# Transformer block with attention, a product-key expert layer and two layer norms

A Trainium2 kernel in Tile, and a series of changes to it. Each change is traced through the code, then its result is given.

The kernel runs the attention half first, leaving its result in `acc`, then normalises it, transposes it into `hhl`, projects queries and picks the top 16 expert pairs per head. A planning loop with the clocks `tP`, `tV` and `tG` emits gate products, top-k work, embedding gates and the first 24 `u` blocks side by side; inside `tc.manual_schedule()` each engine then runs its instructions in the order the code emits them. The last loop alternates `u` blocks and `v` steps for 224 tokens, with small follow-up work deferred through `slots`, while 32 tokens take their experts by indirect gathers into `rows`. Weights stream through `raw`, `hi` and `lo` tiles in a `Queue`. Tile inserts the semaphores, so a wait can point to a later instruction only through a tile slot whose holder is still to be accessed.

## The inputs

The reference program's inputs, by name, type and shape:

~~~text
x: float32 [1, 256, 2048]
p: float32 [1, 1, 256, 256]
positions: int32 [1, 256]
w_in: float32 [1, 2048, 4168]
b_forget: float32 [1, 8]
g_q_norm: float32 [1, 512]
w_uq: float32 [1, 512, 1536]
g_kv_norm: float32 [1, 512]
w_ukv: float32 [1, 512, 2048]
w_out: float32 [1, 2048, 2048]
ln1_g: float32 [1, 2048]
ln1_b: float32 [1, 2048]
peer_wq: float32 [1, 2048, 1024]
peer_keys1: float32 [1, 8, 128, 64]
peer_keys2: float32 [1, 8, 128, 64]
peer_u: float32 [1, 16384, 2048]
peer_v: float32 [1, 16384, 2048]
ple_wgate: float32 [1, 2048, 2048]
ple_wproj: float32 [1, 256, 2048]
ln2_g: float32 [1, 2048]
ln2_b: float32 [1, 2048]
~~~

## The kernel

This version passes the check below. Parts that the changes do not touch are left out, as marked.

~~~python
import itertools
from contextlib import ExitStack
import numpy as np
import concourse.bass as bass
import concourse.tile as tile
from concourse import mybir
from concourse._compat import with_exitstack
F32 = mybir.dt.float32
F32R = mybir.dt.float32r
BF16 = mybir.dt.bfloat16
F16 = mybir.dt.float16
I32 = mybir.dt.int32
U32 = mybir.dt.uint32
AF = mybir.ActivationFunctionType
OP = mybir.AluOpType
AX = mybir.AxisListType
P = 128
T = 256
D = 2048
KT = D // P
NH = 8
NK = 128
TOPK = 16
ALPHA = 2.0 ** 0.25
EPS = 1e-6
NEG = -1e30
OFF_CQ, OFF_CKV, OFF_KR, OFF_FQ, OFF_FK, OFF_FV, OFF_FF, IN_W = 0, 512, 1024, 1088, 2112, 3136, 4160, 4168
CC = {}
# ... lines 29 to 34 left out
CW = _n
CK = CC["swap"][0]
TS = 32
TD = T - TS
NQ = P // TS
CB = 8
@with_exitstack
def block_kernel(ctx: ExitStack, tc: tile.TileContext, xT, xn, cst, pos, wz, wkf, wfv, wuq, wuk, wuv, wo, wq, wg, wp,
                 pT, keysT, lnrows, ut, vt, un, vn, out):
    nc = tc.nc
    V, S, G, PE = nc.vector, nc.scalar, nc.gpsimd, nc.tensor
    keep = ctx.enter_context(tc.tile_pool(name="keep", bufs=1))
    stream = ctx.enter_context(tc.tile_pool(name="stream", bufs=1))
    psum = ctx.enter_context(tc.tile_pool(name="psum", bufs=1, space=bass.MemoryType.PSUM))
    phA = ctx.enter_context(ExitStack())
    psA = phA.enter_context(tc.tile_pool(name="psA", bufs=1, space=bass.MemoryType.PSUM))
    dram = ctx.enter_context(tc.tile_pool(name="dram", bufs=1, space=bass.MemoryType.DRAM))
    def bank(tag, name):
        return (psA if tag == "A" else psum).tile([P, 512], F32, name=name, tag=tag,
                                                  bufs={"A": 4, "B": 2, "C": 2}[tag])
    def load(src, w=2048, parts=1):
        r = stream.tile([P, w], F32, name="raw", tag="raw", bufs=3)
        for i in range(parts):
            c = slice(i * w // parts, (i + 1) * w // parts)
            nc.sync.dma_start(r[:, c], src[:, c])
        return r
    def split(src, lo_eng=None, w=1024, to=None):
        hi, lo = to or (stream.tile([P, w], F32R, name=n, tag=n, bufs=5) for n in ("hi", "lo"))
        S.copy(hi, src)
        (lo_eng or V).tensor_tensor(lo, src, hi.bitcast(F32), op=OP.subtract)
        return hi, lo
    def pieces(src, lo_eng=None, parts=1):
        r = load(src, parts=parts)
        for i in range(2):
            yield split(r[:, i * 1024:(i + 1) * 1024], lo_eng[i] if isinstance(lo_eng, tuple) else lo_eng)
    def b8(name, shape, dt=F32):
        return keep.tile(shape, dt, name=name, tag="b8", bufs=4)
    cs = keep.tile([P, CK], F32, name="cs")
    def cc(name, p0=0, p1=P):
        a, b = CC[name]
        return cs[p0:p1, a:b] if b <= CK else cs1[p0:p1, a - CK:b - CK]
    ident = cc("ident")
    iota = cc("iota")
    identb = keep.tile([P, P], BF16, name="identb")
    maskb = keep.tile([P, P], BF16, name="maskb")
    acc = keep.tile([P, 2, D], F32, name="acc", tag="acc")
    NHL = [keep.tile([P, KT, 2, T], F32R, name="hl", tag="hl")]
    ph1 = ctx.enter_context(ExitStack())
    p1 = ph1.enter_context(tc.tile_pool(name="p1", bufs=1))
    cs1 = p1.tile([P, CW - CK], F32, name="cs1")
    def mm3(ps, whi, wlo, mov, first, last):
        PE.matmul(ps, whi, mov, start=first, stop=False)
        PE.matmul(ps[:, :T], wlo, mov[:, 0], start=False, stop=last)
    def fold(dst, ps, m=P, name="fold"):
        t = stream.tile([P, T], F32, name=name, tag="fold", bufs=4)
        S.copy(t[:m], ps[:m, T:])
        V.tensor_tensor(dst, ps[:m, :T], t[:m], op=OP.add)
    def zsteps(src, dst, mov):
        ps = bank("A", "zps")
        k = 0
        for hi, lo in pieces(src, (V, G)):
            for j in range(8):
                c = slice(j * P, (j + 1) * P)
                mm3(ps, hi[:, c], lo[:, c], mov[:, k], k == 0, k == KT - 1)
                k += 1
            if k == KT:
                fold(dst, ps)
            yield
    xhl = NHL[0]
    WARM = 9
    def natural(psl, sts, hi, lo, first, last, n=512):
        nk = len(sts)
        for t in range(2):
            ts = slice(t * P, (t + 1) * P)
            for j in range(nk):
                c = slice(j * n, (j + 1) * n)
                st = sts[j]
                PE.matmul(psl[t], st[:, 0, ts], hi[:, c], start=first and j == 0, stop=False)
                PE.matmul(psl[t], st[:, 0, ts], lo[:, c], start=False, stop=False)
                PE.matmul(psl[t], st[:, 1, ts], hi[:, c], start=False, stop=last and j == nk - 1)
    def head_tile(name):
        return p1.tile([P, T], F32, name=name, tag="heads", bufs=17)
# ... lines 117 to 134 left out
    zero = p1.tile([P, 512], BF16, name="zero", tag="heads", bufs=17)
# ... lines 136 to 141 left out
    for g in range(4):
        w = slice(g * 288, (g + 1) * 288)
        nc.sync.dma_start(kfr[:, w], wkf[:, w])
        khi, klo = (p1.tile([P, 512], F32R, name="kfw", tag="oT", bufs=12)[:, :288] for _ in range(2))
# ... lines 146 to 168 left out
    posi = p1.tile([P, T], I32, name="posi", tag="heads", bufs=17)
# ... lines 170 to 172 left out
    cosT = p1.tile([P, T], F32, name="cosT")
    sinT = p1.tile([P, T], F32, name="sinT")
    V.tensor_copy(ang, posi)
    V.tensor_scalar(ang, ang, cc("freq"), None, op0=OP.mult)
    MAGIC = 12582912.0
# ... lines 178 to 184 left out
    PI = 3.1415925
# ... lines 186 to 191 left out
    def rope(dst, lhs_plain, lhs_swap, src):
        a = bank("C", "rp")
        if lhs_plain is not None:
            PE.matmul(a[:, :T], lhs_plain, src, start=True, stop=True)
        PE.matmul(a[:, T:], lhs_swap, src, start=True, stop=True)
        t = head_tile("rtmp")
        V.tensor_tensor(t, a[:, T:], sinT, op=OP.mult)
        V.tensor_tensor(dst, src if lhs_plain is None else a[:, :T], cosT, op=OP.mult)
        V.tensor_tensor(dst, dst, t, op=OP.add)
    kr = p1.tile([P, T], F32, name="kr")
    rope(kr, cc("dup", 0, 64), cc("dupswap", 0, 64), kf[0:64])
    F0, F1 = 64, 72
    fg = p1.tile([P, 4, T], F32, name="fg")
# ... lines 205 to 215 left out
    negF = p1.tile([P, T], BF16, name="negF")
    fmid = p1.tile([P, 2 * T], BF16, name="fmid", tag="heads", bufs=17)[:, :T]
    fsel = p1.tile([P, NH], BF16, name="fsel")
# ... lines 219 to 254 left out
    Fq = p1.tile([P, 2, NH], F32, name="Fq")
# ... lines 256 to 264 left out
    def attend(h, qT, kT, extra, scale, fcol, v, outs):
        sps = bank("B", "sps")
        pr = p1.tile([P, 384], F32, name="pr", bufs=2)
        st = p1.tile([P, 2, 4], F32, name="st", bufs=2)
# ... lines 269 to 291 left out
        pt = p1.tile([P, 384], F32, name="pt", bufs=2)
# ... lines 293 to 297 left out
        o = p1.tile([P, 2, T], F32R, name="oT", bufs=12)
# ... lines 299 to 318 left out
    def up_blocks(srcs, mov, dsts):
        i = 0
        for src in srcs:
            for hi, lo in pieces(src):
                for b in range(2):
                    ps = bank("A", "zps")
                    for k in range(4):
                        c = slice((b * 4 + k) * P, (b * 4 + k + 1) * P)
                        mm3(ps, hi[:, c], lo[:, c], mov[:, k], k == 0, k == 3)
                    fold(dsts[i], ps)
                    i += 1
# ... lines 330 to 334 left out
    for i in range(4):
        d_ = head_tile("qrr")
        rope(d_, None, cc("swap"), qr_raw[i])
        qr.append(d_)
    vm = b8("vals", [P, 2, NH * P])
    for _ in value_steps(vm, [[wuv[c]] for c in range(2)], lambda i: [ckv[:, 2 * i + j] for j in range(2)]):
# ... lines 341 to 343 left out
    def wout_part(c, ktg0, heads, first):
# ... lines 345 to 350 left out
        for t in range(2):
            a = acc[:, t, c * 512:(c + 1) * 512]
            if first:
                V.scalar_tensor_tensor(a, a, ALPHA, psl[t], op0=OP.mult, op1=OP.add)
            else:
                V.tensor_tensor(a, a, psl[t], op=OP.add)
    o_mla = []
# ... lines 358 to 372 left out
    st1 = keep.tile([P, 2, 4, 6], F32, name="st1")
    for c in range(4):
        wout_part(c, 0, o_mla, False)
        for t in range(2):
            V.bn_stats(st1[:, t, c], acc[:, t, c * 512:(c + 1) * 512])
    class Queue:
        AHEAD = 3
        def __init__(self, items):
            self.items, self.raws, self.ready = items, [], []
            self.used = 0
        def advance(self, halves, eng=None):
            halves = min(halves, 2 * len(self.items))
            while len(self.raws) < min((halves + 1) // 2 + 2, len(self.items)):
                self.raws.append(load(self.items[len(self.raws)][0]))
            while len(self.ready) < halves:
                n = len(self.ready)
                i = n % 2
                self.ready.append(split(self.raws[n // 2][:, i * 1024:(i + 1) * 1024],
                                        eng or self.items[n // 2][1][i]))
        def get(self, ahead=AHEAD):
            self.advance(self.used + 1 + ahead)
            self.used += 1
            return self.ready[self.used - 1]
    TG = 32
    TB = 8
    NU, PRE = 24, 5
    NC = NK // CB
    order = [("u", b) for b in range(NU, NU + PRE)]
    for i in range(NK):
        order += [("v", i)] + [("u", NU + PRE + i)] * (NU + PRE + i < NK)
    queue = Queue([(wp[i], (G, G)) for i in range(2)] + [(wq[h], (G if h == 2 else V, G)) for h in range(NH)]
                  + [(wg[i], (G, G)) for i in range(16)] + [(ut[b], (G, G)) for b in range(NU)]
                  + [((ut if w == "u" else vt)[i], (V, V)) for w, i in order])
    phl = stream.tile([P, 2, 2, T], F32R, name="phl", tag="hi", bufs=5)
    praw = load(pT, 512).rearrange("p (k t) -> p k t", k=2)
    S.copy(phl[:, :, 0], praw)
    V.tensor_tensor(phl[:, :, 1], praw, phl[:, :, 0].bitcast(F32), op=OP.subtract)
    queue.advance(3)
    ph1.close()
    p2 = ctx.enter_context(tc.tile_pool(name="p2", bufs=1))
    phg = ctx.enter_context(ExitStack())
    pg = phg.enter_context(tc.tile_pool(name="pg", bufs=1))
    in_order = ctx.enter_context(ExitStack())
    in_order.enter_context(tc.manual_schedule())
    def c1(name, shape, dt=F32):
        return p2.tile(shape, dt, name=name, tag="c1", bufs=NU + PRE)
    def tk(name, shape, dt=F32):
        return pg.tile(shape, dt, name=name, tag="tk", bufs=4)
    def small(name, shape, dt=F32):
        return pg.tile(shape, dt, name=name, tag=name, bufs=2)
    def c8(name, shape, dt=F32):
        return pg.tile(shape, dt, name=name, tag="c8", bufs=2)
    def c4(name, shape, dt=F32):
        return pg.tile(shape, dt, name=name, tag="c4", bufs=2)
    mvs = {}
    def ln_stats(stt, t, name, meanwhile=None):
        mv = mvs[t] = keep.tile([P, 2], F32, name=name + "mv", bufs=2)
        V.bn_aggr(mv, stt[:, t])
        V.tensor_scalar(mv[:, 1:2], mv[:, 1:2], EPS, None, op0=OP.add)
        S.activation(mv[:, 1:2], mv[:, 1:2], AF.Sqrt)
        if meanwhile:
            meanwhile()
        V.reciprocal(mv[:, 1:2], mv[:, 1:2])
    pp = [b8("pp", [P, D]) for _ in range(2)]
    def project(c):
        psl = [bank("A", "nat") for _ in range(2)]
        hi, lo = queue.get()
        natural(psl, [phl[:, j] for j in range(2)], hi, lo, True, True)
        for t in range(2):
            S.copy(pp[t][:, c * 512:(c + 1) * 512], psl[t])
    lnr = [c8("row", [P, D]) for _ in range(2)]
    for i in range(2):
        for c in range(0, D, T):
            nc.sync.dma_start(lnr[i][:, c:c + T], bass.AP(tensor=lnrows.tensor, offset=lnrows.offset + i * D + c,
                                                          ap=[[0, P], [1, T]]))
    for t in range(2):
        ln_stats(st1, t, "a")
    for c in range(4):
        for t in range(2):
            a = acc[:, t, c * 512:(c + 1) * 512]
            V.tensor_scalar(a, a, mvs[t][:, 0:1], mvs[t][:, 1:2], op0=OP.subtract, op1=OP.mult)
    for c in range(3):
        project(c)
    hhl = keep.tile([P, KT, 2, T], F32R, name="hl", tag="hl")
    hts = {}
    def transpose_h(k):
        hp = bank("B" if k % 2 else "C", "hp")
        for t in range(2):
            PE.transpose(hp[:, t * P:(t + 1) * P], acc[:, t, k * P:(k + 1) * P], ident)
        ht = stream.tile([P, T], F32, name="ht", tag="fold", bufs=4)
        V.tensor_scalar(ht, hp[:, :T], cc("l1g")[:, k:k + 1], cc("l1b")[:, k:k + 1], op0=OP.mult, op1=OP.add)
        S.copy(hhl[:, k, 0], ht)
        hts[k] = ht
    def rest_h(k):
        V.tensor_tensor(hhl[:, k, 1], hts.pop(k), hhl[:, k, 0].bitcast(F32), op=OP.subtract)
    ky = c4("ky", [P, NH, P])
    nc.sync.dma_start(ky, keysT.rearrange("p (h n) -> p h n", h=NH))
    sc = [b8("sc", [P, NH, T]) for _ in range(2)]
    qh = {}
    ADV = {4: 1, 9: 2}
    PK = 2
    NR = (1, 3, 5)
    def query_steps(heads):
        ps = [bank("A", "zps") for _ in heads]
        w = {}
        for k in range(KT):
            if k % 8 == 0 and len(heads) == 1:
                w[0, k // 8] = queue.get()
            elif k == 0:
                for i in range(len(heads)):
                    for g in range(2):
                        w[i, g] = queue.get(0)
            elif k in ADV:
                queue.advance(queue.used + ADV[k])
            c = slice(k % 8 * P, (k % 8 + 1) * P)
            for i in range(len(heads)):
                hi, lo = w[i, k // 8]
                mm3(ps[i], hi[:, c], lo[:, c], hhl[:, k], k == 0, k == KT - 1)
            yield
        for i, h in enumerate(heads):
            qh[h] = stream.tile([P, T], F32, name="pq", tag="fold", bufs=4)
            fold(qh[h], ps[i])
    def scores(h):
        for i in range(2):
            sp = bank("BC"[i], "rsps")
            for t in range(2):
                PE.matmul(sp[:, t * P:(t + 1) * P], qh[h][i * 64:(i + 1) * 64, t * P:(t + 1) * P],
                          ky[i * 64:(i + 1) * 64, h], start=True, stop=True)
            for t in range(2):
                S.copy(sc[t][:, h, i * P:(i + 1) * P], sp[:, t * P:(t + 1) * P])
    def norm_rows(c):
        cs_ = slice(c * T, (c + 1) * T)
        for i, op in enumerate((OP.mult, OP.add)):
            for t in range(2):
                G.tensor_tensor(acc[:, t, cs_], acc[:, t, cs_], lnr[i][:, cs_], op=op)
    def top16(chains):
        for vals, idx, src, tmp in chains:
            V.max(vals[:, 0:8], src)
        for vals, idx, src, tmp in chains:
            V.max_index(idx[:, 0:8], vals[:, 0:8], src)
        for vals, idx, src, tmp in chains:
            V.match_replace(tmp, vals[:, 0:8], src, -3e38)
        for vals, idx, src, tmp in chains:
            V.max(vals[:, 8:16], tmp)
        for vals, idx, src, tmp in chains:
            V.max_index(idx[:, 8:16], vals[:, 8:16], tmp)
    tops = []
    for t in range(2):
        tv = pg.tile([P, 2, 3 * P], F32, name="tv", tag="tv", bufs=2)
        tops.append((tv[:, 0, :2 * P].rearrange("p (h i k) -> p h i k", h=NH, i=2),
                     tv[:, 1, :2 * P].bitcast(U32).rearrange("p (h i k) -> p h i k", h=NH, i=2),
                     tv[:, 0, 2 * P:].rearrange("p (h k) -> p h k", h=NH),
                     tv[:, 1, 2 * P:].bitcast(U32).rearrange("p (h k) -> p h k", h=NH)))
    scratch = {}
    def topk_halves(t, h0):
        hv, hi_, _, _ = tops[t]
        tmp = scratch[t, h0] = [tk("ttmp", [P, 2 * P]) for _ in range(2)]
        top16([(hv[:, h0 + j, i], hi_[:, h0 + j, i], sc[t][:, h0 + j, i * P:(i + 1) * P],
                tmp[j][:, i * P:(i + 1) * P]) for j in range(2) for i in range(2)])
    def topk_sums(t, h0):
        hv, _, cv, ci = tops[t]
        tmp, cand = scratch.pop((t, h0)), [tk("cand", [P, 2 * P]) for _ in range(2)]
        for j in range(2):
            V.tensor_tensor(cand[j].rearrange("p (a b) -> p a b", a=TOPK),
                            hv[:, h0 + j, 0][:, :, None].to_broadcast([P, TOPK, TOPK]),
                            hv[:, h0 + j, 1][:, None, :].to_broadcast([P, TOPK, TOPK]), op=OP.add)
        top16([(cv[:, h0 + j], ci[:, h0 + j], cand[j], tmp[j]) for j in range(2)])
    GSCALE = 2.0 ** 15
    gst, sel = {}, {}
    def gates_start(t):
        hv, hi_, cv, ci = tops[t]
        hf = tk("hf", [P, NH, 2, TOPK, 2], F16)
        cab = tk("cab", [P, 2, NH * TOPK], U32)
        cf = tk("cf", [P, 2, NH * TOPK], F16)
        V.tensor_copy(hf, hi_[:, :, :, :, None].to_broadcast([P, NH, 2, TOPK, 2]))
        civ = ci.rearrange("p h k -> p (h k)")
        V.tensor_scalar(cab[:, 0], civ, 4, None, op0=OP.arith_shift_right)
        V.tensor_scalar(cab[:, 1], civ, 15, None, op0=OP.bitwise_and)
        V.tensor_copy(cf, cab)
        ge = small("ge", [P, NH, TOPK])
        V.tensor_tensor(ge, cv, cv[:, :, 0:1].to_broadcast([P, NH, TOPK]), op=OP.subtract)
        gst[t] = hf, cf, ge, small("gi", [P, 2, P]), small("gg", [P, P])
    def gates_index(t, i):
        hf, cf, _, gi, _ = gst[t]
        sh = [P, NH * TOPK // 2, TOPK, 2]
        oh = c4("oh", sh, F16)
        V.tensor_tensor(oh, cf[:, i].rearrange("p (a b) -> p a b", b=2)[:, :, None, :].to_broadcast(sh),
                        iotx[:, None].to_broadcast(sh), op=OP.is_equal)
        ov = oh.rearrange("p (h a) x b -> p h a (x b)", h=NH)
        V.tensor_tensor(ov, ov, hf[:, :, i].rearrange("p h x b -> p h (x b)")[:, :, None, :].to_broadcast(
            [P, NH, TOPK // 2, 2 * TOPK]), op=OP.mult)
        V.tensor_reduce(gi[:, i].rearrange("p (a b) -> p a b", b=2), oh.rearrange("p a x b -> p a b x"),
                        axis=AX.X, op=OP.add)
    def gates_exp(t):
        S.activation(gst[t][2], gst[t][2], AF.Exp)
    def gates_norm(t):
        ge, gg = gst[t][2], gst[t][4]
        gs = small("gs", [P, NH])
        V.tensor_reduce(gs, ge, axis=AX.X, op=OP.add)
        V.reciprocal(gs, gs)
        V.tensor_tensor(gg.rearrange("p (h k) -> p h k", h=NH), ge,
                        gs[:, :, None].to_broadcast([P, NH, TOPK]), op=OP.mult)
    def gates_turn(t):
        gi, gg = gst[t][3], gst[t][4]
        gp = bank("C", "gp")
        for i in range(3):
            PE.transpose(gp[:, i * P:(i + 1) * P], gi[:, i] if i < 2 else gg, ident)
        gt = pg.tile([P, 4, P], F16, name="gt", tag="gt", bufs=2)
        gr = small("gr", [P, P])
        S.copy(gt[:, 0:2], gp[:, :256].rearrange("p (i t) -> p i t", i=2))
        S.mul(gr, gp[:, 256:384], GSCALE)
        sel[t] = gt, gr
    def gates_split(t):
        gt, gr = sel[t]
        V.tensor_copy(gt[:, 2], gr)
        V.tensor_tensor(gt[:, 3], gr, gt[:, 2], op=OP.subtract)
    sgs = {}
    def embed(c):
        for t in range(2):
            cs_ = slice(c * 512, (c + 1) * 512)
            V.tensor_tensor(pp[t][:, cs_], pp[t][:, cs_], sgs[c, t], op=OP.mult)
            V.scalar_tensor_tensor(acc[:, t, cs_], acc[:, t, cs_], ALPHA, pp[t][:, cs_], op0=OP.mult, op1=OP.add)
    gel, acts = {}, {}
    def uprod(ps, hi, lo, k):
        for w, m in ((hi, 0), (hi, 1), (lo, 0)):
            PE.matmul(ps[:, :TD], w, hhl[:, k, m, :TD], start=k == 0 and w is hi and m == 0,
                      stop=k == KT - 1 and w is lo)
    def uhalves():
        for b in range(NU):
            ups = bank("B", "ups")
            for g in range(2):
                hi, lo = queue.get()
                for j in range(8):
# ... lines 606 to 608 left out
                    if k == KT - 1:
                        gel[b] = c1("uga", [P, TD])
                        S.activation(gel[b], ups[:, :TD], AF.Gelu)
                    yield
    ND = TD // TG
    gd = dram.tile([ND, P, NK, TG], F32, name="gd")
    iot = pg.tile([P, P, 2], F16, name="iot")
    iotx = iot[:, :TOPK]
    onehot, gsbs = {}, {}
    def gate_onehots(b):
        tok = b * TB
        (gt, _), tl = sel[tok // P], tok % P
        o = c8("onehot", [P, 4, TB // 2, P, 2], F16)
        def rows(i, n):
            return gt[:, i:i + n, tl:tl + TB].rearrange("p i (a b) -> p i a b", b=2)
        for i in range(2):
            V.tensor_tensor(o[:, i], iot[:, None].to_broadcast([P, TB // 2, P, 2]),
                            rows(i, 1)[:, 0][:, :, None, :].to_broadcast([P, TB // 2, P, 2]), op=OP.is_equal)
        for i in range(2):
            V.tensor_tensor(o[:, 2 + i], o[:, 1],
                            rows(2 + i, 1)[:, 0][:, :, None, :].to_broadcast([P, TB // 2, P, 2]), op=OP.mult)
        onehot[b] = o
    def gate_products(b):
        o = onehot.pop(b)
        g, q = divmod(b, TG // TB)
        if q == 0:
            gsbs[g] = [b8("gsb", [P, NK // 2, TG]) for _ in range(2)]
        gsb = gsbs[g]
        for q4 in range(TB // 4):
            gps = bank("C", "gps")
            for j in range(4):
                for i in range(2):
                    a, b2 = divmod(q4 * 4 + j, 2)
                    PE.matmul(gps[:, j * P:(j + 1) * P], o[:, 0, a, :, b2], o[:, 2 + i, a, :, b2],
                              start=i == 0, stop=i == 1)
            gv = gps.rearrange("p (j n) -> p n j", j=4)
            for i in range(2):
                t0 = q * TB + q4 * 4
                S.mul(gsb[i][:, :, t0:t0 + 4], gv[:, i * 64:(i + 1) * 64], 1.0 / GSCALE)
        if q == TG // TB - 1:
            for i in range(2):
                nc.sync.dma_start(gd[g, :, i * 64:(i + 1) * 64], gsb[i])
    q01 = query_steps((0, 1))
    for k in range(KT + 3):
        if k == PK:
            project(3)
        if k < KT:
            transpose_h(k)
        if 1 <= k <= KT:
            rest_h(k - 1)
        if k >= 3:
            next(q01)
        if k in NR:
            norm_rows(NR.index(k))
    V.tensor_copy(iot, iota[:, :, None].to_broadcast([P, P, 2]))
    stages = [(f_, t, h0) for t in range(2) for h0 in range(0, NH, 2) for f_ in (topk_halves, topk_sums)]
    for h in range(2, NH):
        qs = query_steps((h,))
        for k in range(KT):
            next(qs)
            if h == 2 and k == 1:
                next(q01, None)
            if k == 8:
                scores(h - 2)
                if h == 2:
                    scores(1)
        next(qs, None)
        if h >= 3:
            f_, t, h0 = stages.pop(0)
            f_(t, h0)
        if h < 10 - len(NR):
            norm_rows(h + len(NR) - 2)
    hd = dram.tile([TS, D], F32, name="hd")
    G.dma_start(hd, acc[P - TS:, 1])
    HALF, LO_V, LO_G, LEAD, SAFE = 2.8, 1.25, 2.6, 1.5, 2.0
    def wsteps():
        for c in range(4):
            psl = [bank("A", "nat") for _ in range(2)]
            for i in range(8):
                hi, lo = queue.get(0)
                natural(psl, [hhl[:, 2 * i + j] for j in range(2)], hi, lo, i == 0, i == 7)
                if i == 7:
                    if c % 2 == 0:
                        sg = c8("sg", [P, 2, 2, 512])
                    for t in range(2):
                        sgs[c, t] = sg[:, c % 2, t]
                        S.activation(sgs[c, t], psl[t], AF.Sigmoid)
                yield
        uh = uhalves()
        for n, _ in enumerate(uh):
            if n % 8 == 7:
                yield
    NR_ = P // NQ
    xe = p2.tile([P, P], U32, name="xe")
    xg = p2.tile([P, P], F32, name="xg")
    xidx = p2.tile([P, NR_], U32, name="xidx")
    xgate = p2.tile([P, NR_], F32, name="xgate")
    dots = p2.tile([P, NR_], F32, name="dots")
    def chosen():
        gi, gg = gst[1][3], gst[1][4]
        V.scalar_tensor_tensor(xg, gi[:, 0], float(NK), gi[:, 1], op0=OP.mult, op1=OP.add)
        V.tensor_copy(xe, xg)
        V.tensor_copy(xg, gg)
        for q in range(NQ):
            qs_, qc = slice(q * TS, (q + 1) * TS), slice(q * NR_, (q + 1) * NR_)
            G.dma_start(xidx[qs_], xe[P - TS:, qc])
            G.dma_start(xgate[qs_], xg[P - TS:, qc])
    def turned(t):
        gates_turn(t)
        if t == 1:
            vlist.insert(0, (0.8, False, chosen, (), None))
        vlist.insert(0, (0.6, False, gates_split, (t,), None))
        nb = P // TB
        vlist.extend((2.6, False, gate_onehots, (b,), (1.0, gate_products, (b,))) for b in range(t * nb, min((t + 1) * nb, TD // TB)))
    vlist = [(4.7 if f_ is topk_halves else 4.4, True, f_, (t, h0), None) for f_, t, h0 in stages]
    for t in range(2):
        vlist += [(1.4, False, gates_start, (t,), (0.0, gates_exp, (t,))),
                  (4.6, False, gates_index, (t, 0), None), (4.6, False, gates_index, (t, 1), None),
                  (0.8, False, gates_norm, (t,), (0.5, turned, (t,)))]
    later = [(0.0, 0.6, scores, (NH - 2,)), (HALF, 0.6, scores, (NH - 1,))]
    steps = wsteps()
    tP = tV = tG = 0.0
    n = 0
    done = False
    while not done:
        if n % 8 == 2 and 8 < n <= 34:
            vlist.insert(0, (2.7, False, embed, (n // 8 - 1,), None))
        while len(queue.ready) < min(queue.used + 1 + Queue.AHEAD, 2 * len(queue.items)):
            if vlist and vlist[0][1] and tG <= tP + 2 * HALF:
                tG = max(tG, tP) + LO_G
                queue.advance(len(queue.ready) + 1, G)
            else:
                tV += LO_V
                queue.advance(len(queue.ready) + 1, V)
        tV = max(tV, tP - HALF)
        while vlist and tV < tP + LEAD:
            cost, _, f_, a_, then = vlist.pop(0)
            if f_ is topk_halves and a_[1] == NH - 2 and later and n < 2:
                vlist.insert(0, (cost, True, f_, a_, then))
                break
            f_(*a_)
            tV += cost
            if then:
                later.append((tV + SAFE, *then))
        while later and later[0][0] <= tP:
            _, cost, f_, a_ = later.pop(0)
            f_(*a_)
            tP += cost
        done = next(steps, True)
        tP += HALF
        n += 1
    while vlist or later:
        if vlist:
            _, _, f_, a_, then = vlist.pop(0)
            f_(*a_)
            if then:
                later.append((0.0, *then))
        else:
            _, _, f_, a_ = later.pop(0)
            f_(*a_)
    hy = b8("hy", [P, D])
    rows = [b8("rows", [P, D]) for _ in range(3)]
    for q in range(NQ):
        G.dma_start(hy[q * TS:(q + 1) * TS], hd)
    ad = dram.tile([2, P, D], F32, name="ad")
    for t in range(2):
        nc.sync.dma_start(ad[t], acc[:, t])
    phg.close()
    phA.close()
    psV = ctx.enter_context(tc.tile_pool(name="psV", bufs=1, space=bass.MemoryType.PSUM))
    p3 = ctx.enter_context(tc.tile_pool(name="p3", bufs=1))
    accT = keep.tile([P, KT, TD], F32, name="accT", tag="acc")
    st2 = keep.tile([P, 2, 8, 6], F32, name="st2")
    GC = 4
    gbs, fins = {}, []
    slots = [[] for _ in range(4)]
    def defer(n, f_, *a_):
        slots[n].append((f_, a_))
    def slot():
        for f_, a_ in slots.pop(0):
            f_(*a_)
        slots.append([])
    def gather(i):
        if i < 2 * NR_:
            G.indirect_dma_start(out=rows[i % 3], out_offset=None, in_=(un if i < NR_ else vn),
                                 in_offset=bass.IndirectOffsetOnAxis(ap=xidx[:, i % NR_:i % NR_ + 1], axis=0))
    def sparse(i):
        r, j = rows[i % 3], slice(i % NR_, i % NR_ + 1)
        if i < NR_:
            V.scalar_tensor_tensor(r, r, 1.0, hy, op0=OP.mult, op1=OP.mult, accum_out=dots[:, j])
            if i == NR_ - 1:
                S.activation(dots, dots, AF.Gelu)
        elif i == NR_:
            V.tensor_tensor(dots, dots, xgate, op=OP.mult)
            V.tensor_scalar(hy, r, dots[:, j], None, op0=OP.mult)
        else:
            V.scalar_tensor_tensor(hy, r, dots[:, j], hy, op0=OP.mult, op1=OP.add)
        gather(i + 3)
    def gload(c):
        if c < NK // GC:
            gbs[c] = p3.tile([P, ND, GC, TG], F32, name="gb", bufs=2)
            nc.scalar.dma_start(gbs[c], bass.AP(tensor=gd.tensor, offset=gd.offset + c * GC * TG,
                                                ap=[[NK * TG, P], [P * NK * TG, ND], [1, GC * TG]]))
    def gated(b):
        c, j = divmod(b, CB)
        if b % GC == 0:
            gload(b // GC + 1)
        ga = gel.pop(b)
        gv = ga.rearrange("p (g t) -> p g t", t=TG)
        V.tensor_tensor(gv, gv, gbs[b // GC][:, :, b % GC], op=OP.mult)
        if j == 0:
            acts[c] = p3.tile([P, CB, 2, TD], F32R, name="act", bufs=2)
        at = acts[c][:, j]
        S.copy(at[:, 0], ga)
        defer(0, lambda: V.tensor_tensor(at[:, 1], ga, at[:, 0].bitcast(F32), op=OP.subtract))
    def u_out(b, ups):
        t = stream.tile([P, T], F32, name="fold", tag="fold", bufs=4)[:, :TD]
        ga = gel[b] = c1("uga", [P, TD])
        S.copy(t, ups[:, TD:2 * TD])
        defer(0, lambda: V.tensor_tensor(ga, ups[:, :TD], t, op=OP.add))
        defer(1, lambda: S.activation(ga, ga, AF.Gelu))
    def uslots(b):
        ups = bank("B", "ups")
        o = ups[:, :2 * TD].rearrange("p (w t) -> p w t", w=2)
        for g in range(2):
            hi, lo = queue.get()
            for j in range(8):
                k, s_ = g * 8 + j, slice(j * P, (j + 1) * P)
                PE.matmul(o, hi[:, s_], hhl[:, k, :, :TD], start=k == 0, stop=False)
                PE.matmul(ups[:, :TD], lo[:, s_], hhl[:, k, 0, :TD], start=False, stop=k == KT - 1)
            slot()
            if g == 0:
                yield
        defer(0, u_out, b, ups)
        yield
    def v_out(c, e, ps):
        a = accT[:, 2 * e:2 * e + 2]
        if c == 0:
            V.tensor_copy(a, ps[:, :, :TD])
        else:
            V.tensor_tensor(a, a, ps[:, :, :TD], op=OP.add)
        V.tensor_tensor(a, a, ps[:, :, TD:2 * TD], op=OP.add)
        if c == NC - 1:
            defer(0, finish_columns, e)
    def vslots(i):
        c, e = divmod(i, 8)
        ps = psV.tile([P, 2, 512], F32, name="vps", bufs=2)
        at = acts[c]
        for g in range(2):
            hi, lo = queue.get()
            for d in range(2):
                o = ps[:, d, :2 * TD].rearrange("p (w t) -> p w t", w=2)
                for j4 in range(4):
                    j = g * 4 + j4
                    col = slice(j4 * 256 + d * P, j4 * 256 + (d + 1) * P)
                    PE.matmul(o, hi[:, col], at[:, j], start=j == 0, stop=False)
                    PE.matmul(ps[:, d, :TD], lo[:, col], at[:, j, 0], start=False, stop=j == CB - 1)
            slot()
            if g == 0:
                yield
        defer(0, v_out, c, e, ps)
        yield
    def finish_columns(e):
        fin, cs_ = fins[0], slice(e * 256, (e + 1) * 256)
        ps = bank("C", "tps")
        for d in range(2):
            PE.transpose(ps[:, d * P:(d + 1) * P], accT[:, 2 * e + d, :P], ident)
        for d in range(2):
            PE.transpose(ps[:TD - P, 256 + d * P:256 + (d + 1) * P], accT[:, 2 * e + d, P:], ident)
        for t, m in ((0, P), (1, TD - P)):
            V.tensor_tensor(fin[:m, t, cs_], fin[:m, t, cs_], ps[:m, t * 256:(t + 1) * 256], op=OP.add)
        for t in range(2):
            V.bn_stats(st2[:, t, e], fin[:, t, cs_])
    def get_fin():
        fin = keep.tile([P, 4, D], F32, name="fin", tag="hl")
        fins.append(fin)
        for t in range(2):
            nc.scalar.dma_start(fin[:, t], ad[t])
            nc.scalar.dma_start(fin[:, 2 + t], bass.AP(
                tensor=lnrows.tensor, offset=lnrows.offset + (2 + t) * D, ap=[[0, P], [1, D]]))
    def add_y(q):
        fin, qs_ = fins[0], slice(q * 512, (q + 1) * 512)
        ps = bank("C", "yps")
        PE.matmul(ps, cc("sel"), hy[:, qs_], start=True, stop=True)
        defer(0, lambda: V.tensor_tensor(fin[:, 1, qs_], fin[:, 1, qs_], ps, op=OP.add))
    def norm2():
        mb = keep.tile([P, 2], F32, name="mb")
        def quarter(t, c):
            fin, cs_ = fins[0], slice(c * 512, (c + 1) * 512)
            return fin[:, t, cs_], [fin[:, 2 + i, cs_] for i in range(2)]
        def store(t, c):
            nc.sync.dma_start(out[t * P:(t + 1) * P, c * 512:(c + 1) * 512], quarter(t, c)[0])
        def first(t, c):
            a, r2 = quarter(t, c)
            V.scalar_tensor_tensor(a, a, mvs[t][:, 0:1], r2[0], op0=OP.subtract, op1=OP.mult)
        def second(t, c):
            a, r2 = quarter(t, c)
            V.scalar_tensor_tensor(a, a, mvs[t][:, 1:2], r2[1], op0=OP.mult, op1=OP.add)
            store(t, c)
        def others(t, c):
            a, r2 = quarter(t, c)
            S.activation(a, a, AF.Identity, bias=mb[:, t:t + 1], scale=mvs[t][:, 1:2])
            for i, op in enumerate((OP.mult, OP.add)):
                G.tensor_tensor(a, a, r2[i], op=op)
        def begin(t, *meanwhile):
            ln_stats(st2, t, "b", *meanwhile)
            V.scalar_tensor_tensor(mb[:, t:t + 1], mvs[t][:, 0:1], -1.0, mvs[t][:, 1:2], op0=OP.mult, op1=OP.mult)
        begin(0)
        others(0, 3)
        begin(1, lambda: first(0, 0))
        others(1, 3)
        first(0, 1)
        second(0, 0)
        second(0, 1)
        store(0, 3)
        for t, c in ((0, 2), (1, 0), (1, 1), (1, 2)):
            first(t, c)
            second(t, c)
        store(1, 3)
    for i in range(3):
        gather(i)
    gload(0)
    ns, since = 0, 0
    for n, (w, i) in enumerate(order):
        for half, _ in enumerate(uslots(i) if w == "u" else vslots(i)):
            if n and n < PRE:
                gated((n - 1) * 2 + half)
            elif w == "v":
                if not half and i + CB < NK:
                    gated(i + CB)
                if half and ns < 2 * NR_ and (i + 1) * 2 * NR_ >= ns * (NK - NU - PRE - 2):
                    sparse(ns)
                    ns += 1
                if i >= NK - NU - PRE + 3 and not half:
                    since += 1
                    if since == 1:
                        get_fin()
                    elif 5 <= since < 9:
                        add_y(since - 5)
    for _ in range(4):
        slot()
    norm2()
def _constants():
    c = np.zeros((P, CW), np.float32)
    i = np.arange(P)
    def put(name, a):
        c[:, CC[name][0]:CC[name][1]] = a
    put("ident", np.eye(P))
# ... lines 957 to 967 left out
    put("iota", np.tile(i[None, :], (P, 1)))
    put("sel", (i[None, :] >= P - TS) & (i[:, None] % TS == i[None, :] - (P - TS)))
    fsel = np.zeros((P, NH))
    for r in (0, 32, 64):
# ... lines 972 to 979 left out
def _layout(x, p, positions, w_in, b_forget, g_q_norm, w_uq, g_kv_norm, w_ukv, w_out, ln1_g, ln1_b, peer_wq,
            peer_keys1, peer_keys2, peer_u, peer_v, ple_wgate, ple_wproj, ln2_g, ln2_b):
    A = np.ascontiguousarray
    def kmajor(w):
        k, n = w.shape
        return A(w.reshape(k // P, P, n).transpose(1, 0, 2)).reshape(P, -1)
    def chunked(w, g):
        k, n = w.shape
        a = w.reshape(k // (P * g), g, P, n // 512, 512).transpose(3, 0, 2, 1, 4)
        return A(a).reshape(-1, P, g * 512)
# ... lines 990 to 995 left out
    def put(name, a):
        cst[:, CC[name][0]:CC[name][1]] = a
# ... lines 998 to 1023 left out
    k12 = np.concatenate([peer_keys1[0], peer_keys2[0]], 2)
    d["keysT"] = A(k12.transpose(2, 0, 1)).reshape(P, NH * NK)
    d["lnrows"] = np.concatenate([ln1_g[0], ln1_b[0], ln2_g[0], ln2_b[0]])
    u = peer_u[0].reshape(NK, NK, KT, P)
    d["ut"] = A(u.transpose(1, 3, 2, 0)).reshape(NK, P, KT * NK)
    v = peer_v[0].reshape(NK, NK // CB, CB, 8, 256)
    d["vt"] = A(v.transpose(1, 3, 0, 2, 4)).reshape(NK, P, CB * 256)
    d["un"], d["vn"] = A(peer_u[0]), A(peer_v[0])
    return d
_ORDER = ["xT", "xn", "cst", "pos", "wz", "wkf", "wfv", "wuq", "wuk", "wuv", "wo", "wq", "wg", "wp", "pT", "keysT",
          "lnrows", "ut", "vt", "un", "vn"]
def kernel(**inputs):
# ... lines 1036 to 1040 left out
    for name in _ORDER:
        a = np.ascontiguousarray(d[name])
        arrays[f"in_{name}"] = a
        args.append(nc.dram_tensor(f"in_{name}", a.shape, mybir.dt.from_np(a.dtype), kind="ExternalInput").ap())
    out = nc.dram_tensor("out_0", (T, D), F32, kind="ExternalOutput").ap()
# ... lines 1046 to 1050 left out
~~~

## The check

Each version is built for the chip and then run in the instruction-level simulator with its race detector on. The run must end, and the outputs must be finite and agree with the reference within bounds. A version can fail by a data race (a PSUM bank conflict among them), a semaphore race, a deadlock, NaN or inf, wrong values, a read of memory that it has not written, or a refusal by the build. The simulator fills memory that was never written with NaN and refuses most reads of bytes that still belong to an earlier tile. Tile gives a tile its slot at its first write; tiles of one tag take their slots in the order in which the code first writes them, while other ready work may be reordered; a deadlock over slots is found when the kernel is built.

## Change 1, to the kernel above

~~~diff
--- before.py
+++ after.py
@@ -398,8 +398,9 @@
     NU, PRE = 24, 5
     NC = NK // CB
     order = [("u", b) for b in range(NU, NU + PRE)]
+    left, LV = NK - NU - PRE, NK - 12
     for i in range(NK):
-        order += [("v", i)] + [("u", NU + PRE + i)] * (NU + PRE + i < NK)
+        order += [("v", i)] + [("u", NU + PRE + i * left // LV)] * (i < LV and (i + 1) * left // LV > i * left // LV)
     queue = Queue([(wp[i], (G, G)) for i in range(2)] + [(wq[h], (G if h == 2 else V, G)) for h in range(NH)]
                   + [(wg[i], (G, G)) for i in range(16)] + [(ut[b], (G, G)) for b in range(NU)]
                   + [((ut if w == "u" else vt)[i], (V, V)) for w, i in order])
@@ -936,15 +937,15 @@
             elif w == "v":
                 if not half and i + CB < NK:
                     gated(i + CB)
-                if half and ns < 2 * NR_ and (i + 1) * 2 * NR_ >= ns * (NK - NU - PRE - 2):
+                if half and ns < 2 * NR_ and (i + 1) * 2 * NR_ >= ns * (LV - 2):
                     sparse(ns)
                     ns += 1
-                if i >= NK - NU - PRE + 3 and not half:
+                if i >= LV + 1 and not half:
                     since += 1
                     if since == 1:
                         get_fin()
-                    elif 5 <= since < 9:
-                        add_y(since - 5)
+                    elif 4 <= since < 8:
+                        add_y(since - 4)
     for _ in range(4):
         slot()
     norm2()
~~~

The change spreads the remaining `u` blocks over the first 116 `v` steps, paces `sparse` by `LV`, and moves `get_fin` and `add_y` to the last steps. Two things are to be checked: whether `u_out` has filled `gel[b]` before `gated(b)` pops it at every step, and whether each `add_y` addition to `fin[:, 1]` precedes the `V.bn_stats` of those columns in `finish_columns`.

`left` is 99 and `LV` is 116, so `NU + PRE + i * left // LV` names each of blocks 29 to 127 once, and block 127 follows `v` step 115. After `uslots(b)`, `u_out` sets `gel[b]` at the next `slot()`, adds at the second and applies Gelu at the third. Block 29 + x is emitted after step x + 17 or earlier, and `gated` pops it at step x + 21. Three whole steps with two slots each and the first slot of step x + 21 lie between: seven slots for three.

`get_fin` runs at step 117, after block 127 has read `hhl`, whose single `hl` slot `fin` takes. The last `sparse`, `ns` 63, needs `(i + 1) * 64 >= 7182`, so `hy` is complete at step 112. `add_y(q)` runs at step 120 + q and its addition in that step's second slot. `finish_columns(e)` runs no earlier than the second slot of step 121 + e. Columns of `add_y(q)` belong to e = 2q and 2q + 1, and 120 + q is less than 121 + 2q, so every addition precedes its `V.bn_stats`.

Verdict: it passes the check.

Result: the version passed the check.

## Change 2, to the kernel above

~~~diff
--- before.py
+++ after.py
@@ -585,7 +585,7 @@
     def gates_split(t):
         gt, gr = sel[t]
         V.tensor_copy(gt[:, 2], gr)
-        V.tensor_tensor(gt[:, 3], gr, gt[:, 2], op=OP.subtract)
+        V.tensor_tensor(gr, gr, gt[:, 2], op=OP.subtract)
     sgs = {}
     def embed(c):
         for t in range(2):
@@ -617,16 +617,17 @@
     onehot, gsbs = {}, {}
     def gate_onehots(b):
         tok = b * TB
-        (gt, _), tl = sel[tok // P], tok % P
+        (gt, gl), tl = sel[tok // P], tok % P
         o = c8("onehot", [P, 4, TB // 2, P, 2], F16)
         def rows(i, n):
             return gt[:, i:i + n, tl:tl + TB].rearrange("p i (a b) -> p i a b", b=2)
         for i in range(2):
             V.tensor_tensor(o[:, i], iot[:, None].to_broadcast([P, TB // 2, P, 2]),
                             rows(i, 1)[:, 0][:, :, None, :].to_broadcast([P, TB // 2, P, 2]), op=OP.is_equal)
-        for i in range(2):
-            V.tensor_tensor(o[:, 2 + i], o[:, 1],
-                            rows(2 + i, 1)[:, 0][:, :, None, :].to_broadcast([P, TB // 2, P, 2]), op=OP.mult)
+        V.tensor_tensor(o[:, 2], o[:, 1],
+                        rows(2, 1)[:, 0][:, :, None, :].to_broadcast([P, TB // 2, P, 2]), op=OP.mult)
+        for j in range(TB):
+            S.mul(o[:, 3, j // 2, :, j % 2], o[:, 1, j // 2, :, j % 2], gl[:, tl + j:tl + j + 1])
         onehot[b] = o
     def gate_products(b):
         o = onehot.pop(b)
~~~

The change keeps the gate's low part as float32 in `gr` and builds `o[:, 3]` with eight `S.mul` calls, one per token, instead of one vector product. Two things are to be checked: whether each `o[:, 3, j // 2, :, j % 2]` is scaled by the `gl` column of its own token, and whether `gr` holds the residual from `gates_split` until the last `S.mul` reads it.

`rows` splits the eight tokens as `(a b)` with `b=2`, so token j sits at `a = j // 2`, `b = j % 2`. The new loop writes `o[:, 3, j // 2, :, j % 2]` with `gl[:, tl + j:tl + j + 1]`, a per-partition column of token `tl + j`. `gate_products` reads the same `divmod` pair, so the columns agree.

`gr` has its own tag with `bufs=2` and is made once per `t`, so no slot is reused. `gates_split` goes to the head of `vlist`, the one-hots to its end, so the in-place subtract comes first.

The scalar engine now waits on V inside `gate_onehots`. Let V's clock be v before block b. `gate_products(b)` is due at v + 4.6, so if it is still missing, `tP` is below v + 7.4. `gate_onehots(b + 3)` needs `tP` above v + 7.8 + 1.25 − 1.5 = v + 7.55, so it cannot come first. Block b + 2 may, but then the two `gps` of `gate_products(b)` fit the two `C` banks and free its `c8` slot.

Verdict: it passes the check.

Result: the version passed the check.

## Change 3, on top of change 2

~~~diff
--- before.py
+++ after.py
@@ -720,7 +720,7 @@
             vlist.insert(0, (0.8, False, chosen, (), None))
         vlist.insert(0, (0.6, False, gates_split, (t,), None))
         nb = P // TB
-        vlist.extend((2.6, False, gate_onehots, (b,), (1.0, gate_products, (b,))) for b in range(t * nb, min((t + 1) * nb, TD // TB)))
+        vlist.extend((2.0, False, gate_onehots, (b,), (1.0, gate_products, (b,))) for b in range(t * nb, min((t + 1) * nb, TD // TB)))
     vlist = [(4.7 if f_ is topk_halves else 4.4, True, f_, (t, h0), None) for f_, t, h0 in stages]
     for t in range(2):
         vlist += [(1.4, False, gates_start, (t,), (0.0, gates_exp, (t,))),
~~~

The change lowers the planned cost of `gate_onehots` from 2.6 to 2.0, which alters the order in which the `vlist` and `later` loops emit work. Two things are to be checked: whether no `onehot` tile needs a `c8` slot whose holder is read only by a `gate_products` emitted later, and whether each `embed` still reads its `sg` tile without a cycle of waits over `c8`.

Each `gate_onehots` ends with eight `S.mul` calls that need V's `o[:, 1]`, and the evacuations of `gps` follow on the same scalar engine. `c8` and `C` have two slots each. At `n == 46` a due time of 135.0 meets a `tP` that repeated additions of 2.8 leave just under 135.0, so block 4's product slips. From there `n == 52` emits one-hots 13 and 14, then products 12. At `n == 53`, `tP` is 163.6; `tV` is 163.0, then 165.0, both below 165.1. So one-hots 15 and 16 are emitted, and only then products 13 and 14.

Products 13 fill both `C` banks and free one-hot 13, whose slot one-hot 15 takes. One-hot 16 needs the slot of one-hot 14. That needs products 14, whose first `gps` needs a `C` bank. Both banks wait for evacuations queued behind the `S.mul` calls of one-hot 16, which wait for V to write it. The circle is closed.

`embed` is not part of it: `embed(3)` is emitted at `n == 35`, before one-hot 0 at `n == 41`.

Verdict: it deadlocks.

Result: the version deadlocked.

~~~text
DeadlockException: Deadlock detected!
Tile gps_6109 (needed by I-6110, InstMatmult from kernel.py::643) is waiting for a slot of tag 'C' of pool 'psum' (bufs=2); all of that tag's slots are held by gps_6087, gps_6098.
Tile onehot_6075 (needed by I-6076, InstTensorTensor from kernel.py::625) is waiting for a slot of tag 'c8' of pool 'pg' (bufs=2); all of that tag's slots are held by onehot_5996, onehot_6063.
If the tiles on a line above must be live at the same time, raise bufs= for their tag or give some of them another tag.
  line 1047, in kernel: with tile.TileContext(nc) as tc:
~~~

## Change 4, to the kernel above

~~~diff
--- before.py
+++ after.py
@@ -447,12 +447,14 @@
                                                           ap=[[0, P], [1, T]]))
     for t in range(2):
         ln_stats(st1, t, "a")
+    mb1 = keep.tile([P, 1], F32, name="mb1")
+    V.scalar_tensor_tensor(mb1, mvs[1][:, 0:1], -1.0, mvs[1][:, 1:2], op0=OP.mult, op1=OP.mult)
     for c in range(4):
-        for t in range(2):
-            a = acc[:, t, c * 512:(c + 1) * 512]
-            V.tensor_scalar(a, a, mvs[t][:, 0:1], mvs[t][:, 1:2], op0=OP.subtract, op1=OP.mult)
-    for c in range(3):
-        project(c)
+        a = [acc[:, t, c * 512:(c + 1) * 512] for t in range(2)]
+        V.tensor_scalar(a[0], a[0], mvs[0][:, 0:1], mvs[0][:, 1:2], op0=OP.subtract, op1=OP.mult)
+        S.activation(a[1], a[1], AF.Identity, bias=mb1, scale=mvs[1][:, 1:2])
+        if c < 3:
+            project(c)
     hhl = keep.tile([P, KT, 2, T], F32R, name="hl", tag="hl")
     hts = {}
     def transpose_h(k):
~~~

The change normalises the second half of `acc` with `S.activation` and a new bias tile `mb1`, and interleaves the first three `project` calls with that loop. Two things are to be checked: whether the new order of `S.activation` and `project(c)` leaves no cycle of waits between the engines, and whether `mb1` holds minus mean times reciprocal deviation and still fits in `keep`.

The scalar engine now receives, for each `c`, one activation on `acc[:, 1]`, then, for `c` below 3, in `project(c)` the `S.copy` of a new `hi` and two copies into `pp`. The activation waits for `mb1` and `mvs[1]`, which V writes before the loop. `project(0)` raises `queue.ready` to four, so `phl` and four halves fill the five `hi` slots. Half 4, split in `project(1)`, takes the slot of half 0, last read by the matmuls of `project(0)`. The four `A` banks serve two projections, and the third reuses banks whose copies into `pp` were emitted before. V's `lo` of half 4 waits for its `hi`, emitted just before it. Every wait points to something emitted earlier, so no cycle exists.

`ln_stats` ends with `V.reciprocal`, and the new V instruction reads its result. It forms (mean × −1) × reciprocal, and `S.activation` computes scale × x + bias, which is (x − mean) × reciprocal. `mb1` is one F32 column, 4 bytes in a partition, under its own tag, so it competes with no other tile of `keep` for a slot.

Verdict: it passes the check.

Result: the version passed the check.

## Change 5, on top of change 1

~~~diff
--- before.py
+++ after.py
@@ -648,7 +648,7 @@
                 S.mul(gsb[i][:, :, t0:t0 + 4], gv[:, i * 64:(i + 1) * 64], 1.0 / GSCALE)
         if q == TG // TB - 1:
             for i in range(2):
-                nc.sync.dma_start(gd[g, :, i * 64:(i + 1) * 64], gsb[i])
+                nc.scalar.dma_start(gd[g, :, i * 64:(i + 1) * 64], gsb[i])
     q01 = query_steps((0, 1))
     for k in range(KT + 3):
         if k == PK:
@@ -681,6 +681,7 @@
             norm_rows(h + len(NR) - 2)
     hd = dram.tile([TS, D], F32, name="hd")
     G.dma_start(hd, acc[P - TS:, 1])
+    ad = dram.tile([2, P, D], F32, name="ad")
     HALF, LO_V, LO_G, LEAD, SAFE = 2.8, 1.25, 2.6, 1.5, 2.0
     def wsteps():
         for c in range(4):
@@ -728,7 +729,7 @@
                   (0.8, False, gates_norm, (t,), (0.5, turned, (t,)))]
     later = [(0.0, 0.6, scores, (NH - 2,)), (HALF, 0.6, scores, (NH - 1,))]
     steps = wsteps()
-    tP = tV = tG = 0.0
+    tP, tV, tG = 0.0, 6.0, 0.0
     n = 0
     done = False
     while not done:
@@ -758,6 +759,9 @@
         done = next(steps, True)
         tP += HALF
         n += 1
+        if n == 48:
+            for t in range(2):
+                nc.sync.dma_start(ad[t], acc[:, t])
     while vlist or later:
         if vlist:
             _, _, f_, a_, then = vlist.pop(0)
@@ -769,11 +773,6 @@
             f_(*a_)
     hy = b8("hy", [P, D])
     rows = [b8("rows", [P, D]) for _ in range(3)]
-    for q in range(NQ):
-        G.dma_start(hy[q * TS:(q + 1) * TS], hd)
-    ad = dram.tile([2, P, D], F32, name="ad")
-    for t in range(2):
-        nc.sync.dma_start(ad[t], acc[:, t])
     phg.close()
     phA.close()
     psV = ctx.enter_context(tc.tile_pool(name="psV", bufs=1, space=bass.MemoryType.PSUM))
@@ -880,13 +879,11 @@
             V.tensor_tensor(fin[:m, t, cs_], fin[:m, t, cs_], ps[:m, t * 256:(t + 1) * 256], op=OP.add)
         for t in range(2):
             V.bn_stats(st2[:, t, e], fin[:, t, cs_])
-    def get_fin():
-        fin = keep.tile([P, 4, D], F32, name="fin", tag="hl")
-        fins.append(fin)
-        for t in range(2):
-            nc.scalar.dma_start(fin[:, t], ad[t])
-            nc.scalar.dma_start(fin[:, 2 + t], bass.AP(
-                tensor=lnrows.tensor, offset=lnrows.offset + (2 + t) * D, ap=[[0, P], [1, D]]))
+    def get_fin(t):
+        if not fins:
+            fins.append(keep.tile([P, 4, D], F32, name="fin", tag="hl"))
+        G.dma_start(fins[0][:, t], ad[t] if t < 2 else bass.AP(
+            tensor=lnrows.tensor, offset=lnrows.offset + t * D, ap=[[0, P], [1, D]]))
     def add_y(q):
         fin, qs_ = fins[0], slice(q * 512, (q + 1) * 512)
         ps = bank("C", "yps")
@@ -926,24 +923,28 @@
             first(t, c)
             second(t, c)
         store(1, 3)
-    for i in range(3):
-        gather(i)
     gload(0)
     ns, since = 0, 0
     for n, (w, i) in enumerate(order):
         for half, _ in enumerate(uslots(i) if w == "u" else vslots(i)):
+            if n == PRE and not half:
+                for q in range(NQ):
+                    G.dma_start(hy[q * TS:(q + 1) * TS], hd)
+                for j in range(3):
+                    gather(j)
             if n and n < PRE:
                 gated((n - 1) * 2 + half)
             elif w == "v":
                 if not half and i + CB < NK:
                     gated(i + CB)
-                if half and ns < 2 * NR_ and (i + 1) * 2 * NR_ >= ns * (LV - 2):
+                if half and i > 2 and ns < 2 * NR_ and (i + 1) * 2 * NR_ >= ns * (LV - 2):
                     sparse(ns)
                     ns += 1
                 if i >= LV + 1 and not half:
                     since += 1
-                    if since == 1:
-                        get_fin()
+                    if since < 3:
+                        for t in range(2):
+                            get_fin(since - 1 + 2 * t)
                     elif 4 <= since < 8:
                         add_y(since - 4)
     for _ in range(4):
~~~

The change moves the `gd` stores to the scalar queue, stores `ad` at `n == 48`, delays the `hy` loads and first gathers, splits `get_fin` on GpSimd, and starts `tV` at 6.0. Two things are to be checked: whether every `embed` write to `acc` is emitted before the `ad` store, and whether `fin` is first written after the last `uslots` read of `hhl`.

`embed(3)` is put at the head of `vlist` at `n == 34`. No entry costs more than 4.7, so after the inner loop `tV` is below `tP + LEAD` + 4.7, and the start at 6.0 respects that bound. Each iteration adds at most 1.25 for a split and at least 2.8 to `tP`, so the excess shrinks by 1.55. `embed(3)` is therefore emitted by `n == 38`, even with `gates_split` or `chosen` put in front. The `ad` stores follow iteration 47, so all four `embed` writes to `acc` come first.

Block 127, the last reader of `hhl`, follows `v` step 115. `get_fin` first writes `fin` at step 117 and its other two parts at 118. The release of the single `hl` slot thus waits only for earlier work, and `add_y(0)` at step 120 finds `fin[:, 1]` loaded.

`hy` and the first three `rows` are written at step 0 and `sparse` starts at step 3. The last `sparse` still runs at step 112. Each `gd` store follows the `S.mul` writes of `gsb` in the scalar engine's stream.

Verdict: it passes the check.

Result: the version passed the check.

## Change 6, on top of change 5

~~~diff
--- before.py
+++ after.py
@@ -448,12 +448,14 @@
                                                           ap=[[0, P], [1, T]]))
     for t in range(2):
         ln_stats(st1, t, "a")
+    mb1 = keep.tile([P, 1], F32, name="mb1")
+    V.scalar_tensor_tensor(mb1, mvs[1][:, 0:1], -1.0, mvs[1][:, 1:2], op0=OP.mult, op1=OP.mult)
     for c in range(4):
-        for t in range(2):
-            a = acc[:, t, c * 512:(c + 1) * 512]
-            V.tensor_scalar(a, a, mvs[t][:, 0:1], mvs[t][:, 1:2], op0=OP.subtract, op1=OP.mult)
-    for c in range(3):
-        project(c)
+        a = [acc[:, t, c * 512:(c + 1) * 512] for t in range(2)]
+        V.tensor_scalar(a[0], a[0], mvs[0][:, 0:1], mvs[0][:, 1:2], op0=OP.subtract, op1=OP.mult)
+        S.activation(a[1], a[1], AF.Identity, bias=mb1, scale=mvs[1][:, 1:2])
+        if c < 3:
+            project(c)
     hhl = keep.tile([P, KT, 2, T], F32R, name="hl", tag="hl")
     hts = {}
     def transpose_h(k):
@@ -648,7 +650,7 @@
                 S.mul(gsb[i][:, :, t0:t0 + 4], gv[:, i * 64:(i + 1) * 64], 1.0 / GSCALE)
         if q == TG // TB - 1:
             for i in range(2):
-                nc.scalar.dma_start(gd[g, :, i * 64:(i + 1) * 64], gsb[i])
+                nc.sync.dma_start(gd[g, :, i * 64:(i + 1) * 64], gsb[i])
     q01 = query_steps((0, 1))
     for k in range(KT + 3):
         if k == PK:
~~~

The change moves half of the first normalisation to `S.activation` with `mb1`, interleaves the `project` calls, and returns the `gd` stores to the sync queue. Two things are to be checked: whether a `gd` store waiting for `gsb` on the sync queue never holds back a `raw` load that its producers need, and whether the interleaved `S.activation` and `project(c)` order leaves no cycle of waits.

A `gd` store is emitted by `gate_products(b)` with `b % 4 == 3`, after the `S.mul` writes of `gsb`. It waits for those writes, their matmuls and the one-hots, all emitted before it. The halves used by matmuls in between were split earlier, from `raw` tiles loaded earlier still. One wait can point forward: `gate_onehots(b + 2)` needs the `c8` slot of block b. With V's clock at v before block b, it needs `tP` above v + 5.2 + 1.25 − 1.5 = v + 4.95, while `gate_products(b)` is due at v + 4.6. So that product follows in the same iteration, with no load between. No producer of a store needs a later `raw` load.

Per `c` the scalar engine runs the activation, which needs `mb1`, `mvs[1]` and `acc[:, 1]`, all written before the loop, then, for `c` below 3, the `hi` copy and the `pp` copies. `phl` and halves 0 to 3 fill the five `hi` slots in `project(0)`. Half 4 reuses the slot of half 0, read by `project(0)`, and half 5 that of half 1. V's `a[0]` waits for no later scalar work, so no cycle arises.

Verdict: it passes the check.

Result: the version passed the check.

## Change 7, on top of change 2

~~~diff
--- before.py
+++ after.py
@@ -398,8 +398,9 @@
     NU, PRE = 24, 5
     NC = NK // CB
     order = [("u", b) for b in range(NU, NU + PRE)]
+    left, LV = NK - NU - PRE, NK - 12
     for i in range(NK):
-        order += [("v", i)] + [("u", NU + PRE + i)] * (NU + PRE + i < NK)
+        order += [("v", i)] + [("u", NU + PRE + i * left // LV)] * (i < LV and (i + 1) * left // LV > i * left // LV)
     queue = Queue([(wp[i], (G, G)) for i in range(2)] + [(wq[h], (G if h == 2 else V, G)) for h in range(NH)]
                   + [(wg[i], (G, G)) for i in range(16)] + [(ut[b], (G, G)) for b in range(NU)]
                   + [((ut if w == "u" else vt)[i], (V, V)) for w, i in order])
@@ -720,7 +721,7 @@
             vlist.insert(0, (0.8, False, chosen, (), None))
         vlist.insert(0, (0.6, False, gates_split, (t,), None))
         nb = P // TB
-        vlist.extend((2.6, False, gate_onehots, (b,), (1.0, gate_products, (b,))) for b in range(t * nb, min((t + 1) * nb, TD // TB)))
+        vlist.extend((2.0, False, gate_onehots, (b,), (1.0, gate_products, (b,))) for b in range(t * nb, min((t + 1) * nb, TD // TB)))
     vlist = [(4.7 if f_ is topk_halves else 4.4, True, f_, (t, h0), None) for f_, t, h0 in stages]
     for t in range(2):
         vlist += [(1.4, False, gates_start, (t,), (0.0, gates_exp, (t,))),
~~~

The change spreads the remaining `u` blocks over the first 116 `v` steps and lowers the planned cost of `gate_onehots` to 2.0, leaving the conditions for `sparse`, `get_fin` and `add_y` unchanged. Two things are to be checked: whether `get_fin` first writes `fin` only after the last `uslots` read of `hhl`, and whether each `onehot` tile's `c8` slot is freed without a cycle of waits.

`get_fin` still runs at `v` step 102, where `NK - NU - PRE + 3` is 102, while blocks 116 to 127 now follow steps 103 to 115 and read `hhl`. `fin` needs the single `hl` slot of `hhl`, and its DMA on the scalar queue holds back the `S.copy` splits those twelve blocks need. That is a circle, but in the last loop. The planning loop is emitted before it and runs in order, so its fault is met first.

There, `gate_onehots` ends with eight `S.mul` calls, and `c8` and `C` have two slots each. At `n == 53`, `tP` is 163.6 and `tV` is 163.0, then 165.0, both below 165.1. One-hots 15 and 16 are emitted ahead of products 13 and 14. Products 13 fill both `C` banks and free the slot that one-hot 15 takes. One-hot 16 waits for one-hot 14, which products 14 must read. Their `gps` waits for a bank whose evacuation stands behind the `S.mul` calls of one-hot 16. Those wait for V, which waits for the `c8` slot.

Verdict: it deadlocks.

Result: the version deadlocked.

~~~text
DeadlockException: Deadlock detected!
Tile gps_6109 (needed by I-6110, InstMatmult from kernel.py::644) is waiting for a slot of tag 'C' of pool 'psum' (bufs=2); all of that tag's slots are held by gps_6087, gps_6098.
Tile onehot_6075 (needed by I-6076, InstTensorTensor from kernel.py::626) is waiting for a slot of tag 'c8' of pool 'pg' (bufs=2); all of that tag's slots are held by onehot_5996, onehot_6063.
If the tiles on a line above must be live at the same time, raise bufs= for their tag or give some of them another tag.
  line 1048, in kernel: with tile.TileContext(nc) as tc:
~~~
